# A change to a kernel

A Trainium2 kernel in raw Bass. Each change is traced through the code before it is run; then its result is given, and at the end why.

## The inputs

From the reference program:

~~~python
D_MODEL = 1024
BATCH = 1
SEQ = 256
DEPTH = 1
DEC_BATCH = 8
DEC_SEQ = 1
PAST_LEN = 2048
PAGE_SIZE = 128
N_META = 16
D_RNN = D_MODEL
N_GATE_BLOCKS = 16
GATE_BW = D_RNN // N_GATE_BLOCKS
CONV_W = 4
LRU_C = 8.0
N_HEADS = 16
HEAD_DIM = 64
N_KV = 2
GROUP = N_HEADS // N_KV
D_ATTN = N_HEADS * HEAD_DIM
D_KV = N_KV * HEAD_DIM
WINDOW = 128
BLOCK = 128
OFF_Q = D_RNN
OFF_K = OFF_Q + D_ATTN
OFF_V = OFF_K + D_KV
OFF_GR = OFF_V + D_KV
OFF_GA = OFF_GR + D_RNN
D_IN = OFF_GA + D_ATTN
D_MIX = D_RNN + D_ATTN
N_EXPERTS = 32
TOP_K = 4
D_FF = D_MODEL
SWIGLU_LIMIT = 7.0
SWIGLU_ALPHA = 1.702
MOE_BLOCK = 128
EPS = 1e-6
kernel_name = "hawk_swa_sink_moe_step"
_drawn_inputs = setup_inputs
def setup_inputs(seed: int = 0) -> dict:
    key = jax.random.key(seed)
    ks = jax.random.split(key, 28)
    f32 = jnp.float32
    def nrm(k, shape, scale):
        return jax.random.normal(k, shape, f32) * scale
    w_buf = min(WINDOW, PAST_LEN)
    a0 = jax.random.uniform(ks[15], (DEPTH, D_RNN), f32, 0.9, 0.999)
    return {
        "x_prompt": nrm(ks[0], (BATCH, SEQ, D_MODEL), 1.0),
        "x_sample": nrm(ks[1], (DEC_BATCH, DEC_SEQ, D_MODEL), 1.0),
        "cache_k": nrm(ks[2], (DEPTH, DEC_BATCH, w_buf, N_KV, HEAD_DIM), 1.0),
        "cache_v": nrm(ks[3], (DEPTH, DEC_BATCH, w_buf, N_KV, HEAD_DIM), 1.0),
        "state_conv": nrm(ks[4], (DEPTH, DEC_BATCH, CONV_W - 1, D_RNN), 1.0),
        "state_h": nrm(ks[5], (DEPTH, DEC_BATCH, D_RNN), 0.5),
        "meta_tokens": nrm(ks[6], (N_META, D_MODEL), 1.0),
        "norm_mix": 1.0 + nrm(ks[7], (DEPTH, D_MODEL), 0.02),
        "w_in": nrm(ks[8], (DEPTH, D_MODEL, D_IN), D_MODEL ** -0.5),
        "conv_w": nrm(ks[9], (DEPTH, CONV_W, D_RNN), CONV_W ** -0.5),
        "conv_b": nrm(ks[10], (DEPTH, D_RNN), 0.01),
        "w_rg": nrm(ks[11], (DEPTH, N_GATE_BLOCKS, GATE_BW, GATE_BW), GATE_BW ** -0.5),
        "b_rg": nrm(ks[12], (DEPTH, D_RNN), 0.01),
        "w_ig": nrm(ks[13], (DEPTH, N_GATE_BLOCKS, GATE_BW, GATE_BW), GATE_BW ** -0.5),
        "b_ig": nrm(ks[14], (DEPTH, D_RNN), 0.01),
        "lru_lambda": jnp.log(a0) - jnp.log1p(-a0),
        "attn_sinks": nrm(ks[16], (DEPTH, N_HEADS), 0.5),
        "w_out": nrm(ks[17], (DEPTH, D_MIX, D_MODEL), D_MIX ** -0.5),
        "norm_ffn": 1.0 + nrm(ks[18], (DEPTH, D_MODEL), 0.02),
        "w_router": nrm(ks[19], (DEPTH, D_MODEL, N_EXPERTS), D_MODEL ** -0.5),
        "b_router": nrm(ks[20], (DEPTH, N_EXPERTS), 0.01),
        "w_up": nrm(ks[21], (DEPTH, N_EXPERTS, D_MODEL, 2 * D_FF), D_MODEL ** -0.5),
        "b_up": nrm(ks[22], (DEPTH, N_EXPERTS, 2 * D_FF), 0.01),
        "w_down": nrm(ks[23], (DEPTH, N_EXPERTS, D_FF, D_MODEL), D_FF ** -0.5),
        "b_down": nrm(ks[24], (DEPTH, N_EXPERTS, D_MODEL), 0.01),
        "norm_final": 1.0 + nrm(ks[25], (D_MODEL,), 0.02),
    }
def setup_inputs(seed=0):
    import zlib
    import numpy as np
    out = dict(_drawn_inputs(seed))
    spreads = {}
    factors = {'b_rg': 25.01, 'b_ig': 12.166, 'b_up': 8.0, 'b_down': 8.0, 'norm_final': 7.877}
    for name, (base, spread) in spreads.items():
        noise = np.random.default_rng([zlib.crc32(name.encode()), seed]).standard_normal(out[name].shape)
        drawn = base * np.exp(spread * noise) if base else spread * noise
        out[name] = __import__('jax').numpy.asarray(drawn.astype(out[name].dtype))
    for name, factor in factors.items():
        out[name] = (out[name] * factor).astype(out[name].dtype)
    return out
~~~

## The kernel

This version passes the check below. Parts that the changes do not touch are left out, as marked.

~~~python
from collections import namedtuple
from contextlib import ExitStack
import numpy as np
import concourse.bass as bass
from concourse import mybir
F32 = mybir.dt.float32
BF16 = mybir.dt.bfloat16
I32 = mybir.dt.int32
U32 = mybir.dt.uint32
ALU = mybir.AluOpType
ACT = mybir.ActivationFunctionType
AX = mybir.AxisListType
P = 128
D = 1024
KB = D // P
SEQ, N_META, B_S = 256, 16, 8
L = SEQ + N_META
# ... lines 18 to 25 left out
N_HEADS, HEAD, N_KV = 16, 64, 2
GROUP = N_HEADS // N_KV
WINDOW = 128
# ... lines 29 to 31 left out
E_N, TOP_K = 32, 4
# ... lines 33 to 36 left out
CAP = 64
PAIRS = E_N // 2
ROUNDS = -(-NT // CAP)
NB = 512
RING = 8
SLOT = 4096
UP_LOADS = KB
PAIR_LOADS = UP_LOADS + KB // 2
HALF = 8
BLOCK = 2048
COLS = 256
# ... lines 48 to 54 left out
C_ID, C_IOTA = 0, P
C_KEEP = P + CAP * ROUNDS
# ... lines 57 to 69 left out
def shape_constants():
# ... lines 71 to 82 left out
    c[:, C_SEL:C_SL2] = row % E_N == np.arange(E_N)
    for kv in range(N_KV):
        head = GROUP * kv + 2 * (row[:, 0] % 64 // 16) + row[:, 0] // 64
        c[:, C_SL2 + kv] = np.array(SLOPES)[head]
        c[:, C_OH2 + N_HEADS * kv:C_OH2 + N_HEADS * (kv + 1)] = head[:, None] == np.arange(N_HEADS)
    head = row[:, 0] % N_HEADS
    c[:, C_SLD] = np.array(SLOPES)[head]
    c[:, C_OHD:C_END] = head[:, None] == np.arange(N_HEADS)
# ... lines 91 to 101 stand in the diff
RING_FROM = 2 + TRIPLE * (TURNS // PAIR_LOADS // TRIPLE)
# ... lines 103 to 115 stand in the diff
    place = next(p for p in WIDE_SLOT if WIDE_SLOT[p] == slot)
# ... lines 117 to 123 stand in the diff
sp_step gate_done gate_evac staged kc_ready decay_ready tanh_ready ix_ready var_ready
mult_ready drive_ready rnn_gated bias_step score_done biased rowmax negmax sink_exp exp_done denom rden p_scaled
pt_done pt_evac_a pt_evac_v pv_done pv_evac qd_ready dsc_done dsc_ready dst_done
q2_ready d_p_ready last_p_tr q2_p_ready d_pv_done d_pv_ready q2_pv_done q2_pv_ready sinkcol_step
x_biased x_negmax x_sink_exp x_exp x_scaled attn_gated wout_used final_added x2_ready
split_copy split_sub h2_tr logits_done negtop top_exp selb_ready rank_done flag_ready tables_ready gather_oh weight_oh
gather_done xt_ready up_done glu_ready lin_ready sig_ready gated_ready y_ready ytr_done yt_ready gwt_tr
gwt_ready yd_ready combine_done added ring_used window_stored
y_final stored router_step lru_step x_step
""".split()
def program(nc, c_in, vec_cols, x_cols, conv_states, h_states, gate_w, key_cols, cache_k, cache_v, state_conv, w_in,
# ... lines 135 to 138 left out
    with ctx:
# ... lines 140 to 144 left out
        bank = [ctx.enter_context(nc.psum_tensor(f"bank{i}", [P, NB], F32)) for i in range(8)]
        ring = sb("ring", [P, RING, SLOT])
        blocks = ring[:, 0:RING // 2, :].rearrange("p a b -> p (a b)").rearrange("p (a b) -> p a b", a=HALF)
# ... lines 148 to 150 left out
        keep = sb("keep", [P, C_KEEP])
        ident, iota = keep[:, C_ID:C_ID + P], keep[:, C_IOTA:C_KEEP]
# ... lines 153 to 156 left out
        ones = sb("ones", [P, P], BF16)
# ... lines 158 to 193 left out
        kt4, _ = at(o, [3, 4 * HEAD])
# ... lines 195 to 226 left out
        gw, sig_at = at(o, [3, P])
# ... lines 228 to 237 left out
        LG = E_N + TOP_K
        lg, o = at(sig_at, [3, LG])
        mr, o = at(o, [3, LG])
        top, o = at(o, [3, 8])
        ntop, o = at(o, [1, 4])
        tsum, o = at(o, [1, 4])
        ex, o = at(o, [3, E_N])
        selb, o = at(o, [3, E_N], BF16)
        cnt, o = at(o, [1, 4])
# ... lines 247 to 253 stand in the diff
        ones_rows = extra0[:, 0, 2 * D + NB:2 * D + NB + P]
        diag = extra0[:, 0, D + NB:2 * D + NB].rearrange("p (k c) -> p k c", k=KB)
        parts = h_tok[:, :, :].rearrange("p a d -> p (a d)").bitcast(BF16).rearrange("p (t i d) -> p t i d", t=2, i=3)
        upper = ring[:, RING // 2:RING, :].rearrange("p a b -> p (a b)")
# ... lines 258 to 269 left out
        x_raw, xn, sq, kv_t, tanh_t = a_t, b_t, xc, g_r[:, 0:2, :], g_r
# ... lines 271 to 275 left out
        def place(p):
            if p in EXTRA:
                return extra[EXTRA.index(p)], extra_full[EXTRA.index(p)]
            return ring[:, WIDE_SLOT[p], :], ring_full[WIDE_SLOT[p]]
        def msk(lo, n):
            return masks[:, lo - C_KEEP:lo - C_KEEP + n]
# ... lines 282 to 284 left out
        lg_bank = (bank[6][:, 0:E_N], bank[6][:, E_N:2 * E_N], bank[7][:, 0:E_N])
        LAST_ORDER = (0, 2, 4, 1, 3)
        def combined_bank(unit, last):
            return bank[(0, 1, 2, 3, 6)[unit] if last else 6 + unit % 2]
# ... lines 289 to 300 stand in the diff
                if n == 2:
                    eng.dma_start(sdec[:, :, :], conv_states).then_inc(s.state_loaded, 16)
                    eng.dma_start(h0[:, :, :], h_states).then_inc(s.state_loaded, 16)
                    eng.dma_start(wg[:, :, :, :], gate_w).then_inc(s.wgate_loaded, 16)
                elif n == 3:
                    eng.dma_start(masks[:, :], c_in[:, C_KEEP:C_END]).then_inc(s.tables_loaded, 16)
                    eng.dma_start(sinks[:, :], attn_sinks.to_broadcast([P, N_HEADS])).then_inc(s.tables_loaded, 16)
                elif n == 4:
                    eng.dma_start(kc_t[:, :, :], key_cols).then_inc(s.keys_loaded, 16)
                    eng.dma_start(vc[:, :, :], cache_v[0].rearrange("b r k d -> r b (k d)")).then_inc(s.cache_loaded, 16)
                elif n == HALF:
                    eng.dma_start(wr[:, :, :], w_router[0].rearrange("(k p) e -> p k e", p=P)).then_inc(s.router_loaded, 16)
                    eng.dma_start(br[:, :], b_router.to_broadcast([P, E_N])).then_inc(s.router_loaded, 16)
                elif n == 20:
                    eng.wait_ge(s.window_stored, 16 * 10)
                    eng.wait_ge(s.kd_ready, 2)
                    eng.dma_start(x_res[:, :, :], x_cols[:, :, N_META:T]).then_inc(s.x_loaded, 16)
                    eng.wait_ge(s.lru_step, 2 * KB + 3)
                    for part in range(3):
                        eng.dma_start(bias_in[E_N * part:E_N * (part + 1), 0:2 * D], b_up[0]).then_inc(s.bias_loaded, 16)
                        eng.dma_start(bias_in[E_N * part:E_N * (part + 1), 2 * D:], b_down[0]).then_inc(s.bias_loaded, 16)
# ... lines 322 to 324 left out
                if n:
                    eng.dma_start(blocks[:, trunk_slot(n), :], src).then_inc(block_full[trunk_slot(n)], 16)
                if n == 10:
                    eng.wait_ge(s.kvtok_ready, 6)
                    eng.wait_ge(s.cache_loaded, 16)
                    first = L - WINDOW - P
                    for tok, new, win in ((kt4, new_k_p, new_k_s), (vt, new_v_p, new_v_s)):
                        w = tok.rearrange("p t (k r) -> p t k r", k=N_KV)
                        out = new[0, 0]
                        for kv in range(N_KV):
                            eng.dma_start(out[0:P - first, kv, :], w[first:P, 1, kv, 0:HEAD]).then_inc(s.window_stored, 16)
                            eng.dma_start(out[P - first:WINDOW, kv, :], w[0:TAIL_P, 2, kv, 0:HEAD]).then_inc(s.window_stored, 16)
                        eng.dma_start(win[0, :, WINDOW - 1], w[TAIL_P:TAIL, 2, :, 0:HEAD]).then_inc(s.window_stored, 16)
                    eng.dma_start(vc[0:1, :, :], vt[TAIL_P:TAIL, 2, :]).then_inc(s.newkv_loaded, 16)
            half_full = (s.half_full1, s.half_full2, s.half_full3)
            def source(pq, i):
                return w_up[pq, i] if i < UP_LOADS else w_down[pq, i - UP_LOADS]
            def expert_dma(pq, i, dst, full):
                eng.dma_start(dst, source(pq, i)).then_inc(full, 16)
            def piece(pq, i, dst, full, lo, hi):
                eng.dma_start(dst[:, lo:hi], source(pq, i)[:, lo:hi]).then_inc(full, 16)
            eng.wait_ge(s.attn_gated, KB)
# ... lines 347 to 376 stand in the diff
                for n in range(TRIPLE * PAIR_LOADS):
                    eng.wait_ge(s.ring_used, TRIPLE * PAIR_LOADS * it + (WIDE_LOADS + n - NINE + 1))
                    expert_dma(TRIPLE * it + (2 + n // PAIR_LOADS), n % PAIR_LOADS, *place(nine_place(n)))
            for n in range(TURNS, TURNS + 2 * PAIR_LOADS):
                pq, i = 2 + n // PAIR_LOADS, n % PAIR_LOADS
                dst, full = place(nine_place(n))
                eng.wait_ge(s.ring_used, behind(n))
                if pq < PAIRS - 1 or i <= UP_LOADS:
# ... lines 385 to 391 left out
            eng.wait_ge(s.flag_ready, 1)
            more = eng.value_load(flag[0:1, 0:1], min_val=0, max_val=1)
            with eng.If(more > 0):
                with eng.Fori(1, ROUNDS) as rnd:
                    with eng.Fori(0, PAIRS // 2) as it:
                        for n in range(2 * PAIR_LOADS):
                            slot = n % RING
                            eng.wait_ge(s.ring_used, PAIR_LOADS * PAIRS * rnd + 2 * PAIR_LOADS * it + max(n - RING + 1, 0))
# ... lines 400 to 413 left out
        def _(eng):
            eng.memset(ones[:, :], 1.0).then_inc(s.zeroed, 1)
# ... lines 416 to 457 left out
            for i in range(3):
                eng.tensor_copy(rp[:, i, 0:3], rr[:, 0:3] if i else stat[:, 9:12]).then_inc(s.rp_step, 1)
                eng.wait_ge(s.rp_step, 3 * i + 1)
                r = slice(0, TRIO - (0, 8, 40)[i])
                eng.tensor_copy(rt[r, 0:1], rp[r, i, 2:3]).then_inc(s.rp_step, 1)
                eng.tensor_tensor(rr[:, 0:3], rr[:, 0:3] if i else stat[:, 9:12], rp[:, i, 0:3], ALU.subtract)\
                   .then_inc(s.rp_step, 1)
                eng.wait_ge(s.rp_step, 3 * i + 3)
            split(KB - 1)
# ... lines 467 to 475 stand in the diff
            eng.wait_ge(s.head_loaded0, 32)
# ... lines 477 to 484 stand in the diff
                x_scale(k)
            act(stat[:, 12:13], eps[:, :], ACT.Sqrt)
            eng.wait_ge(s.sum_done, 1)
            act(rstd_b, bank[7][:, 0:T], ACT.Sqrt, bias=eps[:, :], scale=1.0 / D).then_inc(s.root, 1)
            def evac(n, dst, **kw):
                eng.wait_ge(s.proj_done, n + 1)
                return act(dst, proj_bank(n)[:, 0:dst.shape[-1]], kw.pop("func", ACT.Copy), **kw)
# ... lines 492 to 605 left out
            def exponentials():
                for t in range(3):
                    n = P if t < 2 else TRIO
                    eng.wait_ge(s.negtop, 1)
                    act(ex[0:n, t, :], lg[0:n, t, 0:E_N], ACT.Exp, bias=ntop[0:n, t:t + 1]).then_inc(s.top_exp, 1)
            eng.wait_ge(s.zeroed, 10)
            eng.wait_ge(s.stored, 16 * 5)
            for m in range(KB):
                tb, cols, half = bank[2 + m % 2], slice(P * m, P * (m + 1)), m // (KB // 2)
# ... lines 615 to 639 left out
            def yd_copy(q, c):
                if c == 0:
                    eng.wait_ge(s.combine_done, 5 * q)
                eng.wait_ge(s.ring_used, PAIR_LOADS * q + (UP_LOADS + 2 * c + 2))
                act(yd[:, NB * c:NB * (c + 1)], bank[4 + c][:, :], ACT.Copy).then_inc(s.yd_ready, 1)
# ... lines 645 to 654 left out
            def xe_copy(q, half):
                eng.wait_ge(s.gather_done, 2 * q + (KB - 2 + half + 1))
# ... lines 657 to 660 left out
            def gwt_copy(q):
                eng.wait_ge(s.gwt_tr, q + 1)
                eng.wait_ge(s.combine_done, 5 * q)
                act(gw_t[:, 0:NT], bank[4][:, 0:NT], ACT.Copy).then_inc(s.gwt_ready, 1)
            def yt_copy(q, half):
                eng.wait_ge(s.ytr_done, 2 * q + (half + 1))
# ... lines 667 to 690 left out
            with eng.If(more > 0):
# ... lines 692 to 698 left out
                eng.wait_ge(s.ring_used, PAIR_LOADS * PAIRS * ROUNDS)
# ... lines 700 to 724 left out
        @block.tensor
        def _(eng):
            mm = eng.matmul
            def keep_warm(n, b):
# ... lines 729 to 735 stand in the diff
                mm(bank[7][:, 0:T], ones_f, ssum, start=True, stop=True).then_inc(s.sum_done, 1)
                eng.wait_ge(s.consts_loaded, 16)
            def scores(j):
                eng.wait_ge(s.proj_evac, BLK_Q + j - 1)
# ... lines 740 to 748 left out
            def p_transposes(j):
                eng.wait_ge(s.pt_evac_a, j)
                eng.wait_ge(s.pt_evac_v, j)
                for p in range(2):
                    eng.wait_ge(s.p_scaled, 2 * (2 * j + p) + 2)
                    for c in range(3):
                        tr = eng.transpose(bank[6 + p][:, P * c:P * (c + 1)], probs[:, 2 * (j % 2) + p, P * c:P * (c + 1)],
                                           ident)
                    tr.then_inc(s.pt_done, 1)
# ... lines 758 to 767 left out
            def after_kv():
                eng.wait_ge(s.kv_evac, 2)
                for i in range(2):
                    for t, (lo, n) in enumerate(TILES):
                        tr = eng.transpose(bank[6 + i][0:n, P * t:P * (t + 1)], kv_t[:, i, lo:lo + n], ident)
                    tr.then_inc(s.kv_tr, 1)
            def keys_major():
                eng.wait_ge(s.kvtok_ready, 6)
                for kv in range(N_KV):
                    for t, (lo, n) in enumerate(TILES):
                        tr = eng.transpose(bank[6 + kv][:, lo:lo + n], kt4[0:n, t, P * kv:P * (kv + 1)], ident[0:n, 0:n])
                    tr.then_inc(s.kd_tr, 1)
            def gates(j):
                eng.wait_ge(s.conv_ready, j + 1)
                eng.wait_ge(s.wgate_loaded, 16)
                if j:
                    eng.wait_ge(s.gate_evac, 3 * j)
                for g in range(2):
                    for h in range(2):
                        c, half = h if g == 0 else 1 - h, slice(64 * h, 64 * h + 64)
# ... lines 788 to 804 left out
            def sample_rows():
                eng.wait_ge(s.dsc_ready, 1)
                eng.wait_ge(s.x_biased, 2)
                eng.transpose(bank[4][:, 0:P], s_t, ident).then_inc(s.dst_done, 1)
            def sample_p():
                eng.wait_ge(s.x_scaled, 3)
                eng.transpose(bank[4][:, 0:P], p_d, ident).then_inc(s.last_p_tr, 1)
            def last_p():
# ... lines 813 to 816 left out
                tr = eng.transpose(bank[4][0:64, 3 * P:4 * P], p_2[:, P:P + 64], ident)
                tr.then_inc(s.last_p_tr, 1)
# ... lines 819 to 827 left out
            def last_pv():
                eng.wait_ge(s.d_pv_ready, 4)
                for kv in range(N_KV):
                    v = slice(HEAD * kv, HEAD * (kv + 1))
                    for p in range(2):
                        o, r = slice(64 * p, 64 * p + 64), slice(64 * p, 64 * p + 64)
                        mm(bank[4][o, 64 * kv:64 * kv + 64], vt[:, 1, v], pt_2[:, kv, r], start=True, stop=False)
                        m = mm(bank[4][o, 64 * kv:64 * kv + 64], vt[0:TAIL_P, 2, v], pt_2[0:TAIL_P, 2 + kv, r],
                               start=False, stop=True)
                m.then_inc(s.q2_pv_done, 1)
            w = blocks[:, trunk_slot(0), :].rearrange("p (k c) -> p k c", k=KB)
# ... lines 839 to 846 stand in the diff
                    eng.wait_ge(s.xn_v, (k + 1) // 2)
                else:
                    eng.wait_ge(s.xn_a, k // 2 + 1 if k < 4 else k - 1)
                for n in range(2):
                    m = mm(proj_bank(n)[:, 0:T], w[:, k, P * n:P * (n + 1)], xn[:, k, :], start=(k == 0), stop=(k == KB - 1))
# ... lines 852 to 855 left out
            for n in range(2, 2 * N_WIN):
                if n % 2 == 0:
                    g = n // 2
                    eng.wait_ge(block_full[trunk_slot(g)], 16 * (g // HALF + 1))
# ... lines 860 to 897 left out
            def out_block(m):
                n = N_WIN + m
                eng.wait_ge(block_full[trunk_slot(n)], 16 * (n // HALF + 1))
# ... lines 901 to 917 left out
                mo.then_inc(s.wout_used, 1)
            def token_rows(m):
# ... lines 920 to 928 left out
                eng.transpose(tb[0:TRIO, 2 * P:3 * P], xt[:, m % 2, 0:TRIO], ident).then_inc(s.h2_tr, 1)
# ... lines 930 to 964 left out
            eng.wait_ge(s.selb_ready, 1)
            eng.wait_ge(s.q2_pv_ready, 1)
            for t in range(3):
                m = P if t < 2 else TRIO
# ... lines 969 to 979 stand in the diff
                eng.wait_ge(s.rp_step, 9)
                mm(bank[b][:, 0:P], rt[0:TRIO, 0:1].to_broadcast([TRIO, P]), g_oh[0:TRIO, 2, :], start=True, stop=False)
                for t in range(2):
                    for i in range(3):
                        m = mm(bank[b][:, 0:P], rp[:, i, t:t + 1].to_broadcast([P, P]), g_oh[:, t, :], start=False,
                               stop=(t == 1 and i == 2))
                m.then_inc(s.rrow_done, 1)
            def gather(q, blocks, b):
                eng.wait_ge(s.gather_oh, q + 1)
                eng.wait_ge(s.split_copy, 6 * (blocks[-1] + 1))
# ... lines 990 to 997 left out
            def gather_half(q, half):
                if half == 0:
                    slot_rows(q, 2)
                gather(q, range(4 * half, 4 * half + 4), half).then_inc(s.gather_done, 1)
            def combine(q, unit, last=False):
                if unit == 0:
                    eng.wait_ge(s.gwt_ready, q + 1)
                    eng.wait_ge(s.yd_ready, 2 * q + (1 if last else 2))
                elif unit == 4 and last:
                    eng.wait_ge(s.yd_ready, 2 * q + 2)
# ... lines 1008 to 1013 left out
                else:
                    for c in range(2):
                        m = mm(b[64 * c:64 * c + 64, :], gw_t[:, 2 * P:2 * P + 64], yd[:, NB * c:NB * (c + 1)],
                               start=True, stop=True)
                m.then_inc(s.combine_done, 1)
            half_full = (s.half_full1, s.half_full2, s.half_full3)
            def y_rows(q, half):
                eng.wait_ge(s.y_ready, 4 * q + (2 * half + 2))
                for i in range(4):
# ... lines 1023 to 1028 stand in the diff
                    if n == FRONT:
                        eng.wait_ge(s.front_full, 16)
                        return front
                    dst, sem = place(wide_place(n))
                    eng.wait_ge(sem, 16 * wide_parts(wide_place(n), range(n + 1)))
                    return dst
                return full
# ... lines 1036 to 1041 stand in the diff
            def again_full(n0, it):
                def full(i):
                    slot = (n0 + i) % RING
                    eng.wait_ge(ring_full[slot], 16 * 2 * PAIR_LOADS // RING * it + 16 * (slot_parts(slot) + (n0 + i) // RING + 1))
                    return ring[:, slot, :]
                return full
            def gamma_rows(half):
                eng.wait_ge(s.gamma_ready, half + 1)
                for i in range(4):
# ... lines 1051 to 1062 stand in the diff
                else:
                    eng.wait_ge(s.y_ready, 4 * q)
                    eng.wait_ge(s.xe_ready, 2 * q)
                    biases(0, 4, 0)
                for i in FIRST_ORDER if first else range(UP_LOADS):
                    h = i // 4
# ... lines 1069 to 1074 stand in the diff
                            for e in range(2):
                                m = mm(bank[2 * h + n][64 * e:64 * e + 64, :], xe[:, k, 64 * e:64 * e + 64],
                                       w[:, kk, e, NB * n:NB * (n + 1)], start=False, stop=(k == KB - 1),
                                       skip_group_check=True)
                                if kk == 1 and n == 1 and e == 1:
# ... lines 1080 to 1104 stand in the diff
                    c, half = divmod(i, 2)
                    if c == 0:
                        eng.wait_ge(s.yt_ready, 2 * q + (half + 1))
                    w = full(UP_LOADS + i).rearrange("p (f e n) -> p f e n", f=4, e=2)
                    for f in range(4):
                        if last and i and f == 2:
                            if i == 2:
                                combine(q, 0, True)
                            eng.wait_ge(half_full[i - 1], 16)
                        if last and i == 3 and f == 3:
                            eng.wait_ge(s.front_full, 32)
                        if i == 0 and f == 3:
                            y_rows(q, 1)
# ... lines 1118 to 1123 stand in the diff
                    if gamma and i < 2:
                        gamma_rows(i)
            pair(0, wide_full(0), True, first=True)
            pair(1, wide_full(1), True)
            with eng.Fori(0, TURNS // (TRIPLE * PAIR_LOADS)) as it:
                for v in range(TRIPLE):
                    pair(TRIPLE * it + (2 + v), nine_full(PAIR_LOADS * v, it), True)
# ... lines 1131 to 1134 left out
            eng.wait_ge(s.flag_ready, 1)
# ... lines 1136 to 1148 left out
        def _(eng):
# ... lines 1150 to 1152 left out
            def stepper(sem):
                done = 0
                def step(ins):
                    nonlocal done
                    ins.then_inc(sem, 1)
                    done += 1
                    eng.wait_ge(sem, done)
                return step
            eng.wait_ge(s.rows_loaded, 16)
            lam = vec[:, LAM:LAM + KB]
            v = [sm[:, 16 + 8 * i:24 + 8 * i] for i in range(5)]
            sp = stepper(s.sp_step)
# ... lines 1165 to 1172 stand in the diff
            eng.wait_ge(s.xr_loaded, 16)
            hi = slice(KB // 2, KB)
            eng.tensor_tensor(sq[:, hi, :], x_raw[:, hi, :], x_raw[:, hi, :], ALU.mult).then_inc(s.sq_done, 1)
            eng.wait_ge(s.sq_done, 2)
            for step, n in enumerate((KB // 2, KB // 4)):
# ... lines 1178 to 1196 left out
            def token_major():
                for i in range(2):
                    eng.wait_ge(s.kv_tr, i + 1)
                    src = bank[6 + i][:, 0:3 * P].rearrange("p (t k d) -> p t k d", t=3, k=N_KV)
                    for dup in range(2 - i):
                        dst = (kt4.rearrange("p t (k r d) -> p t k r d", k=N_KV, r=2)[:, :, :, dup, :] if i == 0
                               else vt.rearrange("p t (k d) -> p t k d", k=N_KV))
                        eng.tensor_copy(dst[:, 0:2], src[:, 0:2]).then_inc(s.kvtok_ready, 1)
                        eng.tensor_copy(dst[0:TAIL, 2], src[0:TAIL, 2]).then_inc(s.kvtok_ready, 1)
# ... lines 1206 to 1221 left out
            eng.wait_ge(s.state_loaded, 32)
# ... lines 1223 to 1244 left out
            eng.wait_ge(s.keys_loaded, 16)
            eng.tensor_copy(kc_t[:, :, 0], kv_t[:, 0, L:T]).then_inc(s.kc_ready, 1)
            eng.wait_ge(s.tables_loaded, 32)
            eng.tensor_copy(tri[:, :], msk(C_TRI, P + TRIO)).then_inc(s.tables_ready, 1)
            eng.tensor_copy(pick[:, :], masks[0:3 * E_N, C_SEL - C_KEEP:C_SEL - C_KEEP + E_N]).then_inc(s.tables_ready, 1)
            eng.wait_ge(s.tables_ready, 2)
            eng.tensor_copy(chosen[:, :].rearrange("p (e c) -> p e c", e=2),
                            pick[:, 0:2].unsqueeze(2).to_broadcast([3 * E_N, 2, CAP])).then_inc(s.tables_ready, 1)
# ... lines 1253 to 1255 left out
            for n, c in enumerate((C_OH2, C_OH2 + N_HEADS, C_OHD)):
                eng.tensor_tensor(msk(c, N_HEADS), msk(c, N_HEADS), sinks[:, :], ALU.mult).then_inc(s.sinkcol_step, 1)
                eng.wait_ge(s.sinkcol_step, 2 * n + 1)
                eng.tensor_reduce(snk[:, n:n + 1], msk(c, N_HEADS), AX.X, ALU.add).then_inc(s.sinkcol_step, 1)
            def attention_bias(j):
# ... lines 1261 to 1270 left out
                for p in range(2):
# ... lines 1272 to 1274 left out
                    eng.tensor_reduce(sm[:, col + 2:col + 3], buf[:, 0:P], AX.X, ALU.max).then_inc(s.rowmax, 1)
                    eng.tensor_reduce(sm[:, col + 3:col + 4], buf[:, P:3 * P], AX.X, ALU.max).then_inc(s.rowmax, 1)
# ... lines 1277 to 1303 left out
            def extra_bias(n, buf, width, dist, slope, scores):
# ... lines 1305 to 1308 left out
                eng.tensor_reduce(sm[:, col + 1:col + 2], buf, AX.X, ALU.max).then_inc(s.x_step, 1)
# ... lines 1310 to 1384 left out
            eng.wait_ge(s.bias_loaded, 16 * 6)
            eng.tensor_copy(bias_parts[:, :], bias_in[:, :]).then_inc(s.bias_step, 1)
            for part in range(1, 3):
                r = slice(0, E_N * (3 - part))
                eng.wait_ge(s.bias_step, 2 * part - 1)
                eng.tensor_tensor(bias_in[r, :], bias_in[r, :], bias_parts[r, :], ALU.subtract).then_inc(s.bias_step, 1)
                eng.wait_ge(s.bias_step, 2 * part)
                eng.tensor_copy(bias_parts[r, :], bias_in[r, :]).then_inc(s.bias_step, 1)
            eng.wait_ge(s.x_loaded, 16)
            eng.wait_ge(s.zeroed, 10)
            for m in range(KB):
                eng.wait_ge(s.wout_used, m + 1)
# ... lines 1397 to 1407 left out
            router_step = stepper(s.router_step)
# ... lines 1409 to 1412 left out
            eng.tensor_reduce(stat[:, 0:3], ss[:, :, :], AX.X, ALU.add).then_inc(s.sumsq, 1)
            eng.tensor_copy(lt_trio, raw_lg[:, 2 * P:NT].unsqueeze(1).to_broadcast([P, 3, B_S])).then_inc(s.lt_ready, 1)
# ... lines 1415 to 1431 left out
            eng.tensor_tensor(selb[:, :, :], lg[:, :, 0:E_N], mr[:, :, 0:E_N], ALU.not_equal).then_inc(s.selb_ready, 1)
            eng.tensor_scalar(ntop[:, 0:3], top[:, :, 0], -1.0, None, ALU.mult).then_inc(s.negtop, 1)
            eng.wait_ge(s.rank_done, 1)
# ... lines 1435 to 1440 left out
            def gather_hots(q, pq, slots):
                rk = rank_m[:, :, bass.ds(2 * pq, 2)].unsqueeze(3).to_broadcast(shape)
                if not isinstance(q, int) or q:
                    eng.wait_ge(s.gather_done, 2 * q + (KB - 2))
                    eng.wait_ge(s.weight_oh, q)
                eng.tensor_tensor(g_oh.rearrange(view, e=2), slots.unsqueeze(1).unsqueeze(1).to_broadcast(shape), rk,
                                  ALU.is_equal).then_inc(s.gather_oh, 1)
            def weight_hots(q, pq):
                wt = wts[:, :, bass.ds(2 * pq, 2)].unsqueeze(3).to_broadcast(shape)
                eng.wait_ge(s.gather_oh, q + 1)
                if not isinstance(q, int) or q:
                    eng.wait_ge(s.gwt_tr, q)
                eng.tensor_tensor(gw.rearrange(view, e=2), g_oh.rearrange(view, e=2), wt, ALU.mult)\
                   .then_inc(s.weight_oh, 1)
# ... lines 1455 to 1460 left out
            def gating(q):
                def clamp(n):
                    if n % 2 == 0:
                        eng.wait_ge(s.up_done, 2 * q + (n // 2 + 1))
                    else:
                        eng.wait_ge(s.ring_used, PAIR_LOADS * q + 4 * (n // 2 + 1))
# ... lines 1467 to 1486 left out
            def xe_scale(q, pq):
# ... lines 1488 to 1490 left out
                   .then_inc(s.xe_ready, 1)
                eng.wait_ge(s.ring_used, PAIR_LOADS * (q - 1) + (UP_LOADS + 1))
                eng.tensor_copy(chosen[:, :].rearrange("p (e c) -> p e c", e=2),
                                pick[:, bass.ds(2 * pq, 2)].unsqueeze(2).to_broadcast([3 * E_N, 2, CAP]))\
# ... lines 1495 to 1501 stand in the diff
            eng.wait_ge(s.rrow_ready, 1)
            for j in range(KB):
                eng.wait_ge(s.gather_done, j + 1)
# ... lines 1505 to 1517 left out
            eng.wait_ge(s.ring_used, FIRST_ORDER.index(FRONT) + 1)
# ... lines 1519 to 1538 left out
            for half in range(2):
                r = slice(64 * half, 64 * half + 64)
                eng.wait_ge(s.gamma_done, half + 1)
# ... lines 1542 to 1566 left out
            for step, unit in enumerate(LAST_ORDER):
# ... lines 1568 to 1577 left out
                elif step == 3:
                    eng.wait_ge(s.squares, 3 * KB + 3)
                    eng.tensor_copy(rr[0:B_S, 0:1], stat[64:TRIO, 2:3]).then_inc(s.sumsq, 1)
                    eng.tensor_copy(rr[64:TRIO, 0:1], stat[0:B_S, 2:3]).then_inc(s.sumsq, 1)
# ... lines 1582 to 1641 left out
~~~

## The check

Each version is built for the chip and then run in the instruction-level simulator with its race detector on. The run must end, and the outputs must be finite and agree with the reference within bounds. A version can fail by a data race, a semaphore race, a deadlock, NaN or inf, wrong values, a read of memory that it has not written, or a refusal by the build. The simulator fills memory that was never written with NaN and refuses most reads of bytes that still belong to an earlier tile. The race detector takes semaphore waits and drains, with what follows from them, as order. Queue order serves between TensorE's matmuls and transposes, except in the row-tile case below; on another engine it does not order a compute instruction's write after an earlier compute instruction's read, whatever the distance. It also counts as data races, when nothing orders them, two engines on one PSUM bank and 32-partition quadrant, reads included; two matmuls from different row tiles of one tiling mode into one bank and quadrant; and two Pool instructions in which different Q7 cores both read or both write the same 16 partitions, the cores being counted from each operand's start partition. A wait on an engine's compute instruction covers its earlier compute instructions. Most reads of SBUF or PSUM bytes last written under another tensor's name are refused, padding included.

## Change 1, to the kernel above

~~~diff
--- before.py
+++ after.py
@@ -91,11 +91,14 @@
     return c
 WIDE = 10
 FRONT = 3
-EXTRA = (1, 2)
-WIDE_SLOT = {0: 4, 3: 5, 4: 6, 5: 7, 6: 0, 7: 1, 8: 2, 9: 3}
+EXTRA = (2, 3)
+WIDE_SLOT = {0: 4, 1: 5, 4: 6, 5: 7, 6: 0, 7: 1, 8: 2, 9: 3}
 WIDE_LOADS = 2 * PAIR_LOADS
-HALVED = 5
-FIRST_ORDER = (0, 1, 2, 4, 3, 5, 6, 7)
+HALVED = 11
+SPLIT = 9
+FIRST_ORDER = (0, 4, 1, 5, 2, 3, 6, 7)
+RELEASED = (0, 4, 1, 5, 2, 6, 7, 8, 9, 10)
+AHEAD = (0, 4, 1)
 NINE = 9
 TRIPLE = 3
 TURNS = 4 * TRIPLE * PAIR_LOADS
@@ -103,13 +106,13 @@
 def trunk_slot(n):
     return (n + HALF - 1) % HALF
 def wide_place(n):
-    return (n - (n > FRONT)) % WIDE
+    return RELEASED.index(n) if n <= WIDE else (n - WIDE - 1) % WIDE
 def wide_before(n):
-    return n - WIDE - 1 if n - WIDE - 1 < FRONT else n - WIDE
+    return RELEASED[n - WIDE - 1] if n - WIDE - 1 < WIDE else n - WIDE
 def wide_parts(place, loads):
-    return sum(2 if WIDE < n <= WIDE + HALVED else 1 for n in loads if n != FRONT and wide_place(n) == place)
+    return sum(2 if WIDE <= n <= WIDE + HALVED else 1 for n in loads if n != FRONT and wide_place(n) == place)
 def nine_place(n):
-    return wide_place(WIDE_LOADS - WIDE + n % NINE)
+    return wide_place(WIDE_LOADS + n % NINE)
 def nine_parts(n):
     return wide_parts(nine_place(n), range(WIDE_LOADS)) + n // NINE + 1
 def slot_parts(slot):
@@ -117,7 +120,7 @@
     turns = sum(1 for n in range((PAIRS - 2) * PAIR_LOADS) if nine_place(n) == place)
     return wide_parts(place, range(WIDE_LOADS)) + turns
 SEMS = """
-head_loaded0 head_loaded1 xr_loaded x_loaded consts_loaded tables_loaded rows_loaded state_loaded wgate_loaded keys_loaded bias_loaded
+head_loaded0 head_loaded1 head_loaded2 xr_loaded x_loaded consts_loaded tables_loaded rows_loaded state_loaded wgate_loaded keys_loaded bias_loaded
 extra_full0 extra_full1 front_full gamma_done gamma_ready router_loaded cache_loaded newkv_loaded zeroed consts_set squares sumsq rp_step half_full1 half_full2 half_full3 half_used rrow_done rrow_ready xe_ready lt_ready
 root rstd_ready xn_a xn_v sq_done sq_add sum_done y_scaled inv_ready h_ready kv_evac gates_sig proj_done
 proj_evac xr_ready kv_tr kvtok_ready kd_tr kd_ready conv_step conv_ready sp_exp
@@ -247,7 +250,7 @@
         ntop, tsum = ntop[:, 0, :], tsum[:, 0, :]
         extra1, o = at(MOE, [1, SLOT])
         extra0, o = at(o, [1, SLOT])
-        extra = (extra1[:, 0, :], extra0[:, 0, :])
+        extra = (extra0[:, 0, :], extra1[:, 0, :])
         front = area[:, 0:SLOT]
         extra_full = (s.extra_full0, s.extra_full1)
         norm_b, norm_t, junk = extra0[:, 0, 0:D], extra0[:, 0, D:D + NB], extra1[:, 0, :]
@@ -289,12 +292,12 @@
         block = ctx.enter_context(nc.Block())
         @block.sync
         def _(eng):
+            head = blocks[:, trunk_slot(0), :]
             eng.dma_start(vec[:, :], vec_cols).then_inc(s.rows_loaded, 16)
-            head = blocks[:, trunk_slot(0), :]
-            for part, sem in enumerate((s.head_loaded0, s.head_loaded1)):
-                c, k = slice(2 * COLS * part, 2 * COLS * (part + 1)), slice(2 * part, 2 * part + 2)
-                eng.dma_start(head[:, c], w_in[0][:, c]).then_inc(sem, 16)
+            for k, sem in ((0, s.head_loaded0), (1, s.head_loaded1)):
                 eng.dma_start(x_raw[:, k, :], x_cols[:, k, :]).then_inc(sem, 16)
+            eng.dma_start(x_raw[:, 2:KB // 2, :], x_cols[:, 2:KB // 2, :]).then_inc(s.head_loaded2, 16)
+            eng.dma_start(head[:, 2 * COLS:4 * COLS], w_in[0][:, 2 * COLS:4 * COLS]).then_inc(s.head_loaded2, 16)
             eng.dma_start(x_raw[:, KB // 2:, :], x_cols[:, KB // 2:, :]).then_inc(s.xr_loaded, 16)
             eng.dma_start(head[:, 4 * COLS:], w_in[0][:, 4 * COLS:]).then_inc(block_full[trunk_slot(0)], 16)
             for n in range(TRUNK):
@@ -347,30 +350,39 @@
             eng.wait_ge(s.bias_step, 5)
             eng.wait_ge(s.rnn_gated, 4)
             eng.wait_ge(s.staged, 2)
-            for n in [n for n in range(WIDE + 1) if n != FRONT] + [FRONT]:
-                if n == FRONT:
-                    dst, full = front, s.front_full
-                    eng.wait_ge(s.wout_used, KB)
-                else:
+            for n in range(WIDE):
+                if n != FRONT:
                     dst, full = place(wide_place(n))
                     if wide_place(n) not in EXTRA and WIDE_SLOT[wide_place(n)] < RING // 2:
                         eng.wait_ge(s.wout_used, 2 * WIDE_SLOT[wide_place(n)] + 2)
-                expert_dma(0, n, dst, full)
+                    expert_dma(0, n, dst, full)
+            dst, full = place(wide_place(WIDE))
+            for half in range(2):
+                eng.wait_ge(s.wout_used, KB - 1 + half)
+                piece(0, WIDE, dst, full, SLOT // 2 * half, SLOT // 2 * (half + 1))
+            expert_dma(0, FRONT, front, s.front_full)
             for n in range(WIDE + 1, WIDE_LOADS):
                 dst, full = place(wide_place(n))
                 before = wide_before(n)
+                turn = FIRST_ORDER.index(before) if before < UP_LOADS else before
                 if n <= WIDE + HALVED:
-                    turn = FIRST_ORDER.index(before)
                     eng.wait_ge(s.half_used, turn - (turn > FIRST_ORDER.index(FRONT)) + 1)
                     piece(n // PAIR_LOADS, n % PAIR_LOADS, dst, full, 0, SLOT // 2)
                     eng.wait_ge(s.ring_used, turn + 1)
                     piece(n // PAIR_LOADS, n % PAIR_LOADS, dst, full, SLOT // 2, SLOT)
                 else:
-                    eng.wait_ge(s.ring_used, before + 1)
+                    eng.wait_ge(s.ring_used, turn + 1)
                     expert_dma(n // PAIR_LOADS, n % PAIR_LOADS, dst, full)
             def behind(n):
                 return WIDE_LOADS + n - (WIDE if n < NINE else NINE) + 1
             for n in range(TRIPLE * PAIR_LOADS):
+                if n == SPLIT:
+                    dst, full = place(nine_place(n))
+                    eng.wait_ge(s.half_used, PAIR_LOADS - 1 + 2)
+                    piece(2 + n // PAIR_LOADS, n % PAIR_LOADS, dst, s.half_full1, 0, SLOT // 2)
+                    eng.wait_ge(s.ring_used, behind(n))
+                    piece(2 + n // PAIR_LOADS, n % PAIR_LOADS, dst, full, SLOT // 2, SLOT)
+                    continue
                 eng.wait_ge(s.ring_used, behind(n))
                 expert_dma(2 + n // PAIR_LOADS, n % PAIR_LOADS, *place(nine_place(n)))
             with eng.Fori(1, TURNS // (TRIPLE * PAIR_LOADS)) as it:
@@ -467,9 +479,11 @@
         @block.scalar
         def _(eng):
             act = eng.activation
+            for k, sem in ((0, s.head_loaded0), (1, s.head_loaded1)):
+                c = slice(COLS * k, COLS * (k + 1))
+                eng.dma_start(blocks[:, trunk_slot(0), c], w_in[0][:, c]).then_inc(sem, 16)
             eng.wait_ge(s.consts_set, 2)
             act(stat[:, 15:16], eps[:, :], ACT.Exp)
-            eng.dma_start(keep[:, :], c_in[:, 0:C_KEEP]).then_inc(s.consts_loaded, 16)
             def x_scale(k):
                 act(xn[:, k, :], x_raw[:, k, :], ACT.Copy, scale=vec[:, NRM + k:NRM + k + 1]).then_inc(s.xn_a, 1)
             eng.wait_ge(s.rows_loaded, 16)
@@ -477,8 +491,10 @@
             x_scale(0)
             eng.wait_ge(s.sp_step, 3)
             act(sm[:, 8:16], sm[:, 0:8], ACT.Exp).then_inc(s.sp_exp, 1)
+            eng.dma_start(keep[:, :], c_in[:, 0:C_KEEP]).then_inc(s.consts_loaded, 16)
+            eng.wait_ge(s.head_loaded2, 32)
+            x_scale(2)
             eng.wait_ge(s.head_loaded1, 32)
-            x_scale(2)
             act(sq[:, 0:KB // 2, :], x_raw[:, 0:KB // 2, :], ACT.Square).then_inc(s.sq_done, 1)
             eng.wait_ge(s.xr_loaded, 16)
             for k in range(KB // 2, KB):
@@ -729,7 +745,9 @@
                 for _ in range(n):
                     mm(b[:, :], ones[:, :], ones[:, 0:1].to_broadcast([P, NB]), start=True, stop=True)
             eng.wait_ge(s.zeroed, 1)
-            keep_warm(14, bank[7])
+            for _ in range(16):
+                mm(bank[7][:, 0:8], ones[:, :], ones[:, 0:8], start=True, stop=True)
+            keep_warm(7, bank[7])
             def norm_sum():
                 eng.wait_ge(s.sq_add, 3)
                 eng.wait_ge(s.zeroed, 2)
@@ -839,8 +857,10 @@
             for k in range(KB):
                 if k == 0:
                     eng.wait_ge(s.head_loaded0, 32)
+                elif k == 1:
+                    eng.wait_ge(s.head_loaded1, 32)
                 elif k == 2:
-                    eng.wait_ge(s.head_loaded1, 32)
+                    eng.wait_ge(s.head_loaded2, 32)
                 elif k == 4:
                     eng.wait_ge(block_full[trunk_slot(0)], 16)
                 if k in (1, 3):
@@ -969,11 +989,12 @@
                 for t2 in range(t + 1):
                     k = P if t2 < 2 else B_S
                     own = tri[0:k, 0:P] if t < 2 else tri[0:k, P:P + TRIO]
-                    mm(bank[4][0:m, E_N * t:E_N * (t + 1)], own if t2 == t else ones[0:k, 0:m], selb[0:k, t2, :],
-                       start=(t2 == 0), stop=(t2 == t))
+                    mr = mm(bank[4][0:m, E_N * t:E_N * (t + 1)], own if t2 == t else ones[0:k, 0:m], selb[0:k, t2, :],
+                            start=(t2 == 0), stop=(t2 == t))
+            mr.then_inc(s.rank_done, 1)
             for t in range(3):
                 k = P if t < 2 else B_S
-                m = mm(bank[4][0:1, 3 * E_N:4 * E_N], ones[0:k, 0:1], selb[0:k, t, :], start=(t == 0), stop=(t == 2))
+                m = mm(bank[7][0:1, 0:E_N], ones[0:k, 0:1], selb[0:k, t, :], start=(t == 0), stop=(t == 2))
             m.then_inc(s.rank_done, 1)
             def slot_rows(q, b):
                 eng.wait_ge(s.gather_oh, q + 1)
@@ -1023,6 +1044,16 @@
                     tr = eng.transpose(bank[6 + half][:, P * i:P * (i + 1)],
                                        y_e[:, P * (4 * half + i):P * (4 * half + i + 1)], ident)
                 tr.then_inc(s.ytr_done, 1)
+            def turned_rows(q, first):
+                y_rows(q, 0)
+                eng.wait_ge(s.weight_oh, q + 1)
+                eng.wait_ge(s.yd_ready, 2 * q)
+                if first:
+                    eng.wait_ge(s.flag_ready, 1)
+                for t in range(3):
+                    n = P if t < 2 else B_S
+                    tr = eng.transpose(bank[4][:, P * t:P * t + n], gw[0:n, t, :], ident[0:n, 0:n])
+                tr.then_inc(s.gwt_tr, 1)
             def wide_full(q):
                 def full(i):
                     n = PAIR_LOADS * q + i
@@ -1036,6 +1067,8 @@
             def nine_full(n0, it):
                 def full(i):
                     dst, sem = place(nine_place(n0 + i))
+                    if n0 + i == SPLIT:
+                        eng.wait_ge(s.half_full1, 16)
                     eng.wait_ge(sem, 16 * TRIPLE * PAIR_LOADS // NINE * it + 16 * nine_parts(n0 + i))
                     return dst
                 return full
@@ -1051,12 +1084,14 @@
                     m = mm(bank[3][:, P * i:P * (i + 1)], ones_rows, diag[:, 4 * half + i, :], start=True, stop=True)
                 m.then_inc(s.gamma_done, 1)
             def first_rows(j):
+                if j == 1:
+                    eng.wait_ge(s.flag_ready, 1)
                 if j >= 2:
                     eng.wait_ge(s.xt_ready, j - 1)
                 gather(0, (j,), 6 + j % 2).then_inc(s.gather_done, 1)
             def pair(q, full, pipelined, first=False, last=False, gamma=False):
                 if first:
-                    keep_warm(4, bank[7])
+                    keep_warm(4, bank[5])
                     slot_rows(q, 5)
                     first_rows(0)
                     first_rows(1)
@@ -1069,6 +1104,8 @@
                     w = full(i).rearrange("p (k e c) -> p k e c", k=2, e=2)
                     for kk in range(2):
                         k = 2 * (i % 4) + kk
+                        if first and i == UP_LOADS - 1 and kk:
+                            turned_rows(q, first)
                         if first and h == 0:
                             eng.wait_ge(s.xt_ready, k + 1)
                         for n in range(2):
@@ -1080,25 +1117,17 @@
                                     m.then_inc(s.ring_used, 1)
                                 elif k == KB - 1 and e == 1:
                                     m.then_inc(s.up_done, 1)
-                                elif first and i != FRONT and n == 1 and e == 1:
+                                elif (i != FRONT if first else i == 0) and n == 1 and e == 1:
                                     m.then_inc(s.half_used, 1)
-                        if first and h == 0 and k < 3:
-                            first_rows(2 * k + 2)
-                            first_rows(2 * k + 3)
+                    if first and i in AHEAD:
+                        first_rows(2 * AHEAD.index(i) + 2)
+                        first_rows(2 * AHEAD.index(i) + 3)
                     if pipelined and not first and 1 <= i <= 5:
                         combine(q - 1, i - 1)
-                    if i == UP_LOADS - 2:
-                        if pipelined and not first:
+                    if i == UP_LOADS - 2 and not first:
+                        if pipelined:
                             eng.wait_ge(s.added, 5 * q)
-                        y_rows(q, 0)
-                        eng.wait_ge(s.weight_oh, q + 1)
-                        eng.wait_ge(s.yd_ready, 2 * q)
-                        if first:
-                            eng.wait_ge(s.flag_ready, 1)
-                        for t in range(3):
-                            n = P if t < 2 else B_S
-                            tr = eng.transpose(bank[4][:, P * t:P * t + n], gw[0:n, t, :], ident[0:n, 0:n])
-                        tr.then_inc(s.gwt_tr, 1)
+                        turned_rows(q, first)
                 eng.wait_ge(s.gwt_ready, q + 1)
                 biases(4, 6, 4)
                 for i in range(4):
@@ -1118,6 +1147,8 @@
                         for e in range(2):
                             m = mm(bank[4 + c][64 * e:64 * e + 64, :], y_t[:, 4 * half + f, 64 * e:64 * e + 64],
                                    w[:, f, e, :], start=False, stop=(half == 1 and f == 3), skip_group_check=True)
+                        if first and f == 1:
+                            m.then_inc(s.half_used, 1)
                     m.then_inc(s.ring_used, 1)
                     if i in (1, 2) and pipelined and not last:
                         gather_half(q + 1, i - 1)
@@ -1165,8 +1196,7 @@
             sp(eng.tensor_scalar(v[0], lam, -1.0, None, ALU.mult))
             sp(eng.tensor_tensor(v[1], v[0], lam, ALU.min))
             sp(eng.tensor_copy(sm[:, 0:8], v[1]))
-            for part, sem in enumerate((s.head_loaded0, s.head_loaded1)):
-                k = 2 * part + 1
+            for k, sem in ((1, s.head_loaded1), (3, s.head_loaded2)):
                 eng.wait_ge(sem, 32)
                 eng.tensor_scalar(xn[:, k, :], x_raw[:, k, :], vec[:, NRM + k:NRM + k + 1], None, ALU.mult)\
                    .then_inc(s.xn_v, 1)
@@ -1495,7 +1525,8 @@
                    .then_inc(s.xe_ready, 1)
             first = iota[:, 0:CAP]
             gather_hots(0, 0, first)
-            router_step(eng.tensor_reduce(cnt[0:1, 0, 0:1], bank[4][0:1, 3 * E_N:4 * E_N], AX.X, ALU.max))
+            eng.wait_ge(s.rank_done, 2)
+            router_step(eng.tensor_reduce(cnt[0:1, 0, 0:1], bank[7][0:1, 0:E_N], AX.X, ALU.max))
             eng.tensor_scalar(flag[:, :], cnt[0:1, 0, 0:1], float(CAP), None, ALU.is_gt).then_inc(s.flag_ready, 1)
             eng.wait_ge(s.rrow_done, 1)
             eng.tensor_copy(rrow, bank[5][:, 0:P]).then_inc(s.rrow_ready, 1)
~~~

### Trace

1. Hunks in order.
- Constants: `EXTRA`, `WIDE_SLOT`, `HALVED`, `SPLIT`, `FIRST_ORDER`, `RELEASED`, `AHEAD`.
- Place functions: `wide_place`, `wide_before`, `wide_parts`, `nine_place`.
- `head_loaded2` is added; `extra` becomes `(extra0, extra1)`.
- Sync head loads are reshaped; two head columns move to the scalar queue and the `keep` load moves later.
- Sync expert loads: load 10 in two pieces, loads 11 to 21 in pieces, and load `n == SPLIT` in pieces with `s.half_full1`.
- Tensor: warm-up, head waits, rank and count matmuls (count to bank 7, `rank_done` reaches 2), `turned_rows`, the `nine_full` wait, a `flag_ready` wait in `first_rows`, `keep_warm` on bank 5, new `half_used` increments.
- Vector: head waits, and the count read from bank 7.

2. Places. `RELEASED` gives load 0 to place 0, 4 to 1, 1 to 2, 5 to 3, 2 to 4, 6 to 5, 7 to 6, 8 to 7, 9 to 8, 10 to 9. Load 3 goes to `front`, and `wide_parts` tests `n != FRONT` before calling `wide_place`, so `index(3)` is never evaluated. Loads 11 to 23 get places 0 to 9, then 0, 1, 2. For 11 to 20 `wide_before` gives `RELEASED[n - 11]`; for 21, 22, 23 it gives 11, 12, 13. Each is the previous owner of that place. Places 2 and 3 are extra0 and extra1, and the other eight map to eight distinct ring slots.

3. Load 10 goes to slot 3, that is blocks 6 and 7. Its halves wait for `wout_used` 7 and 8. `trunk_slot(17 + m)` is m, with N_WIN = 4352/256 = 17 from the shapes, so blocks 6 and 7 are released at exactly those counts. `front` follows a wait for 8, as it needs. Two parts are counted for load 10 because the bound is now `WIDE <= n`.

4. Does `half_used` count properly? Pair 0 increments at kk 0 of loads 0, 4, 1, 5, 2, 6, 7 (values 1 to 7), then at f == 1 of loads 8 to 11 (values 8 to 11). Waits: load 11 wants 1, load 15 (before 2, turn 4) wants 5, load 16 (before 6, turn 6) wants 6, load 18 wants 8, load 21 (before 11) wants 11. All agree. f 0 and 1 are the first 2048 columns of a slot, so the first half is really consumed. `ring_used` counts the front load as well, and `turn + 1` includes it.

5. Turns. `nine_place(n)` is (13 + n % 9) % 10: places 3 to 9, 0, 1, as before the change. Load 23 stays alone in place 2, still extra0. For n = 9 the place is 3, last held by n = 0 (pair 2, i = 0). Its first half waits for `half_used` 13: 11 from pair 0, 12 from pair 1 at i == 0, 13 from pair 2 at i == 0. Its second half waits for `ring_used` 24 + 9 - 9 + 1 = 25. The place is free each time.

6. Which semaphores carry those halves? `piece(..., dst, s.half_full1, 0, SLOT // 2)` adds 16 to `half_full1`; the second half adds 16 to the place's own semaphore. `nine_parts(9)` for place 3 is 1 + 2 + 2 = 5, matching loads 5, 14 (two), n = 0 and n = 9. The consumer waits `eng.wait_ge(s.half_full1, 16)` and then the place, so this read is ordered.

7. Has `half_full1` another user? In the down part of `pair` stands, unchanged, `if last and i and f == 2: ... eng.wait_ge(half_full[i - 1], 16)`, with `half_full = (s.half_full1, s.half_full2, s.half_full3)`. At i = 1 the last pair waits for `half_full1 >= 16`. After n = 9 the semaphore already holds 16, from pair 2. No printed line clears it.

The issuing lines 385 to 391 are left out. But sync cuts the last pair's loads beyond `UP_LOADS` (the branch `pq < PAIRS - 1 or i <= UP_LOADS` takes the rest), and its own tuple `half_full` is defined beside `piece`.

Before the change the threshold 16 was what held PE back before f = 2 and f = 3, the upper 2048 columns. Now it is passed at once, while that half's transfer may be in flight.

8. Could another wait cover that half? `full(UP_LOADS + 1)` waits for the place's count, taken before f = 0. The f == 2 wait exists because that count does not speak for the upper half. `front_full` 32 is waited for only at i == 3. The Trainium skill's DMA page says two DMAs are not ordered by sharing a queue and that only the full completion count means the data has landed. So PE's read of the last pair's load 9, columns 2048 onward, is unordered against its DMA write.

9. Remaining places: gating. The gating wait `4 * (n // 2 + 1)` looks short for pair 0, whose h = 0 now ends at `ring_used` 6. `eng.wait_ge(s.ring_used, FIRST_ORDER.index(FRONT) + 1)` evaluates to 6 and stands after the row work.

10. Gathers. `AHEAD` issues rows 2 and 3 after i = 0, rows 4 and 5 after i = 4, rows 6 and 7 after i = 1. Load 1 needs `xt_ready` 4, whose rows are already issued; load 5 (h = 1) uses k 2 and 3 after load 1 waited for them. No cycle appears.

11. Count in bank 7. The vector waits `rank_done` 2 before the reduce, and row 1 of the gather into bank 7 waits `flag_ready`, which follows that reduce. The rank read in bank 4 happens beside PE writes to bank 7, a different bank. `turned_rows` writes bank 4 only after `flag_ready`. Bank 5's earlier readers, ahead of `keep_warm`, cannot all be told from the printed lines.

12. Head. `head_loaded0`, 1 and 2 each receive two transfers, 32 in all. Scalar's square over k 0 to 3 follows waits on all three; the vector's k = 3 waits on `head_loaded2`. PE's k = 3 is covered by its k == 2 wait. These close.

13. Weighing. The placement and release counts are right. The reused `half_full1` leaves its later wait already satisfied, so the last pair's second half of down load 1 is read with no order behind its DMA. The forecast is a data race there on every schedule; a semaphore complaint on the same counter is the second possibility.

Verdict before the run: it fails with a data race (chance of passing: 7 in 100).

### Result

The version failed with a data race.

~~~text
RaceCondition: Single-core race (core 0)
READ(ring) without proper synchronization with prior op WRITE(ring) that updates half_full1 to 32, but this READ only waited on half_full1 >= 16. The prior op is SDMA packets on HWDGE queue of SP (qSPDynamicHW) engines 0,1,2,3,4,5,6,7,8,9,10,11,12,13,14,15 (#261 on engine 0).
Prior Instruction I-624 :  SP DMACopy out=[dt.float32@ring_set+2048:[[32768, 128], [1, 2048]]] in=[dt.float32@in_w_down_set+31983616:[[4096, 128], [1, 2048]]] queue=qSPDynamicHW mode=Copy oob_is_err=True cce_op=AluOpType.bypass single_packet=False ant_dge_precooked=True  update:S[half_full1]+=16
Current Instruction I-4253 :  PE Matmult wait:S[half_full1]>=16 out=[dt.float32@bank4_set:[[512, 64], [1, 512]]] in=[dt.float32@ring_set+2048:[[32768, 128], [1, 512]], dt.float32@area_set+1792:[[15232, 128], [1, 64]]] start_tensor_calc=False stop_tensor_calc=False tile_size=(128, 64) tile_position=(0, 0) 
~~~

## Trying a fix

Steps 7 and 8 found it: I-624, pair 15's down load 1 from column 2048, takes half_full1 to 32, while I-4253 waited for 16, already given by load SPLIT. The last pair must wait for 32 at i == 1; half_full2 and half_full3 keep 16.

~~~diff
--- before.py
+++ after.py
@@ -1140,5 +1140,5 @@
                             if i == 2:
                                 combine(q, 0, True)
-                            eng.wait_ge(half_full[i - 1], 16)
+                            eng.wait_ge(half_full[i - 1], 32 if i == 1 else 16)
                         if last and i == 3 and f == 3:
                             eng.wait_ge(s.front_full, 32)
~~~

The count 32 needs both full completions, so it covers the upper half of the last pair's load. That DMA is issued behind ring_used waits that follow the last wait for 16, so the earlier waits stay sound. A deadlock would need another user of the last branch in left-out lines. The remaining risk is a second race hidden by this late one, likely in the closing rows of extra0 and extra1. Chance of passing: 85 in 100.

The patched version passed the check.

The run confirms that the raised threshold closes the reported race and that no second fault shows in the simulator; the patched version was not run on a chip. The patch cures the fault and keeps the early half of load `SPLIT`: the last pair now waits for both transfers counted on `half_full1`, and gives up no overlap. Another place to mend is the `n == SPLIT` branch, with a semaphore of its own there and in `nine_full`.

## Why change 1 failed

A wait for at least a count speaks for a transfer only if the count cannot be reached without that transfer's full increment. So a wait on that transfer's own semaphore, where nothing clears or lowers it, must include that increment and every other increment of the semaphore, except those ordered after the wait or after the increments that the wait counts. The race detector follows that rule, and it agrees with the DMA page of the Trainium skill: data has landed only when the full increment has arrived.

Before the change no printed line gave the counter an earlier increment, so 16 stood for the last pair's own transfer. A chip could read stale weights as well, if the DMA is late (not run).

The trace in hindsight. The forecast was right. Steps 6 to 8 decided it: a second producer of 16 on `half_full1` and an unchanged threshold. Step 7 rested on lines 385 to 391, left out; the message confirms that an SP DMA of `w_down` raises the counter to 32. Recounted and holding: the places in step 2, the `half_used` values 1 to 11 in step 4, 12 and 13 with `ring_used` 25 in step 5, the five parts of step 6. The semaphore complaint named as second possibility in step 13 did not come first, and the patched version passes with both increments on the same counter. That pass also settles, for the simulator, the bank 5 doubt in step 11.

To carry over. When a change adds an increment to an existing semaphore, find every other wait on that semaphore. Where the new increment is ordered before the increments that a wait counts, raise that wait's threshold. Where it is ordered after the wait, or after the increments that the wait counts, the threshold may stay. Where no such order holds, let the wait count every increment, add an order or use a semaphore of its own.
